# A change to a kernel

A Trainium2 kernel in Tile for eight cores. Each change is traced through the code before it is run; then its result is given, and at the end why.

## The inputs

From the reference program:

~~~python
D_MODEL = 1024
BATCH = 1
SEQ = 512
DEPTH = 1
CHUNK = 64
POOL_WINDOWS = (2, 4, 8, 16)
N_POOL_GROUPS = len(POOL_WINDOWS)
POOL_WIDTH = D_MODEL // 2
POOL_GROUP_DIM = POOL_WIDTH // N_POOL_GROUPS
SSM_HEAD_DIM = 64
SSM_WIDTH = 3 * D_MODEL // 2
SSM_HEADS = SSM_WIDTH // SSM_HEAD_DIM
SSM_GROUPS = 4
SSM_STATE = 128
CONV_WIDTH = 4
MIX_WIDTH = POOL_WIDTH + SSM_WIDTH
CONV_CHANNELS = SSM_WIDTH + 2 * SSM_GROUPS * SSM_STATE
IN_PROJ_WIDTH = POOL_WIDTH + SSM_WIDTH + CONV_CHANNELS + SSM_HEADS
D_FF = 2816
FFN_RES_WEIGHT = 0.5
N_SUBLAYERS = 3
NORM_EPS = 1e-5
kernel_name = "hybrid_pool_ssd_macaron_adaln_block"
_first_inputs = setup_float32
~~~

The reference program's inputs, by name, type and shape, before any split over the cores:

~~~text
x: bfloat16 [1, 512, 1024]
c: bfloat16 [1, 1024]
w_ada: bfloat16 [1, 1024, 9216]
b_ada: bfloat16 [1, 9216]
norm_g: bfloat16 [1, 3, 1024]
ffn1_in: bfloat16 [1, 1024, 5632]
ffn1_out: bfloat16 [1, 2816, 1024]
w_in: bfloat16 [1, 1024, 4632]
w_pool: bfloat16 [1, 4, 128, 128]
pool_scale: bfloat16 [1, 512]
conv_w: bfloat16 [1, 4, 2560]
conv_b: bfloat16 [1, 2560]
dt_bias: bfloat16 [1, 24]
a_log: bfloat16 [1, 24]
d_skip: bfloat16 [1, 24]
ssm_norm_g: bfloat16 [1, 1536]
w_out: bfloat16 [1, 2048, 1024]
ffn2_in: bfloat16 [1, 1024, 5632]
ffn2_out: bfloat16 [1, 2816, 1024]
final_g: bfloat16 [1024]
~~~

## The kernel

This version passes the check below. Parts that the changes do not touch are left out, as marked.

~~~python
import ml_dtypes
import numpy as np
import concourse.bass as bass
import concourse.tile as tile
from concourse import mybir
BF, F32 = mybir.dt.bfloat16, mybir.dt.float32
AF = mybir.ActivationFunctionType
ALU = mybir.AluOpType
AX = mybir.AxisListType
CORE8 = ("core_a", "core_b", "hbm")
GROUPS = [list(range(8))]
EPS = 1e-5
NH = 2
T = 256
J = 32
def input_shard_spec():
    return {
        "c": (None, CORE8),
        "w_ada": (None, CORE8, None),
        "ffn1_out": (None, CORE8, None),
        "ffn2_out": (None, CORE8, None),
        "w_pool": (None, ("core_a", "core_b"), None, "hbm"),
# ... lines 23 to 30 left out
    ident = np.eye(128, dtype=np.float32)
# ... lines 32 to 42 left out
        bands.append(np.concatenate([first, rest, prev], axis=1))
# ... lines 44 to 49 left out
def kernel(tc, ins, outs):
# ... lines 51 to 59 left out
    with ExitStack() as es:
        pool = es.enter_context(tc.sbuf_pool(name="sbuf", bufs=1))
        work = es.enter_context(tc.sbuf_pool(name="work", bufs=2))
        psum = es.enter_context(tc.psum_pool(name="psum", bufs=8))
        def pt(shape, dt, name):
            return pool.tile(shape, dt, name=name)
        def ps(dt=F32, cols=512):
            return psum.tile([128, cols], dt, name="ps", tag="ps")
        def bk(v):
            return v.unsqueeze(2).to_broadcast([128, 8, J])
        def bj(v):
            return v.unsqueeze(1).to_broadcast([128, 8, J])
        def b3(v, n):
            return v.unsqueeze(2).to_broadcast([128, 3, n])
        crow = pt([1, 128], BF, "crow")
        ADA_N = [16, 8, 24, 24]
        ADA_B = [0, 16, 24, 48]
        wa = [pt([128, 128 * n], BF, f"wa{i}") for i, n in enumerate(ADA_N)]
        x_sb = [pt([128, 2, 1024], BF, f"x{h}") for h in range(NH)]
        x_own = pt([64, 1024], BF, "x_own")
        rowsA = pt([104, 128], BF, "rowsA")
# ... lines 81 to 88 left out
        wtm = pt([128, 8, 387], BF, "wtm")
        wpool = pt([128, 64], BF, "wpool")
        wo = pt([128, 2, 1024], BF, "wo")
        w2, w2o = w1, w1o
        ident, upper, lower, ones, forbid = (tabs[:, a, :] for a in range(5))
        ada_r = [pt([128, 8, n], F32, f"ada_r{i}") for i, n in enumerate(ADA_N)]
        rs_r = [[pt([128, 8, T], BF, f"rs{s}{h}") for h in range(NH)] for s in range(2)] + [None]
        ag_r = [[pt([128, 8 * J, 8], BF, f"ag{s}{h}") for h in range(NH)] for s in range(2)]
        ss_r = [pt([128, 8, 2], F32, f"ss{h}") for h in range(NH)]
        LAST = [(0, 0, 32), (1, 0, 16), (1, 16, 16)]
        rs_r[2] = [pt([128, 8, 8 * n], BF, f"rs2{i}") for i, (_, _, n) in enumerate(LAST)]
        fin_r = [pt([4 * n, 8, 256], BF, f"fin{i}") for i, (_, _, n) in enumerate(LAST)]
        bufs = ada_r + sum(rs_r, []) + sum(ag_r, []) + ss_r + fin_r
        es.enter_context(tc.manual_schedule())
        cc = es.enter_context(tc.collective(replica_groups=GROUPS, shared_outs=[b[:] for b in bufs], sems=len(bufs)))
        sem_of = {id(b): s for b, s in zip(bufs, cc.sems)}
        def gather(dst, src, pattern="R p f -> S p R f", view=None):
            n = cc.remote_dma_broadcast_einops(dst[:] if view is None else view, src, remote_sem=sem_of[id(dst)], repeat=pattern)
            cc.wait_inc(sem_of[id(dst)], n, acquire=[dst[:]])
        def alltoall(dst, src):
            n = cc.remote_dma_broadcast_einops(dst[:], src, remote_sem=sem_of[id(dst)], rearrange="R p S f -> S p R f")
            cc.wait_inc(sem_of[id(dst)], n, acquire=[dst[:]])
        queue = []
        WINDOW = 4
        def sync_dep(inst, on, why):
            tc.add_manual_dep(inst.ins, on.ins.name, mybir.DependencyInfo(mybir.DependencyClass.Sync, mybir.DependencyReason.DATA), reason=why)
        def load(dst, src, behind=None, window=None):
            window = window or WINDOW
            i = nc.sync.dma_start(out=dst, in_=src)
            if behind is not None:
                sync_dep(i, behind, "load gate")
            elif len(queue) >= window:
                sync_dep(i, queue[-window], "load window")
            queue.append(i)
        w_ada = ins["w_ada"][0]
        def load_ada(i, parts, behind=None):
            n = 128 * ADA_N[i] // parts
            for q in range(parts):
                load(wa[i][:, q * n:q * n + n], w_ada[:, 128 * ADA_B[i] + q * n:128 * ADA_B[i] + q * n + n], behind)
                behind = None
        def load_x(h):
            load(x_sb[h][:], ins["x"][0, T * h:T * h + T, :].rearrange("(a p) d -> p a d", a=2))
        def load_ffn_in(dst, src, windows=(WINDOW,) * 8, pause=0, between=None):
            f = src[0].rearrange("(k p) (g f) -> p k g f", p=128, g=2)
            for i, (k, window) in enumerate(zip((0, 4, 1, 5, 2, 6, 3, 7), windows)):
                if between and i == pause:
                    between()
                load(dst[:, k, :].rearrange("p (g f) -> p g f", g=2), f[:, k, :, bass.ds(sp * 352, 352)], window=window)
        def load_ffn_out(dst, src):
            for k in range(2):
                load(dst[:, k, :], src[0, 128 * k:128 * k + 128, :])
            load(dst[0:96, 2, :], src[0, 256:352, :])
        wi = ins["w_in"][0].rearrange("(k p) f -> p k f", p=128)
        sg = sp // 2
        def load_w_in(dst, off, n, step):
            for k in range(0, 8, step):
                load(dst[:, k:k + step, :], wi[:, k:k + step, bass.ds(off, n)])
        def small_loads1():
            nc.gpsimd.dma_start(out=rowsA[0:72, :], in_=ins["b_ada"][0].rearrange("(m p) -> m p", p=128))
            nc.gpsimd.dma_start(out=rowsA[72:96, :], in_=ins["norm_g"][0].rearrange("s (m p) -> (s m) p", p=128))
            nc.gpsimd.dma_start(out=rowsA[96:104, :], in_=ins["final_g"].rearrange("(m p) -> m p", p=128))
            nc.gpsimd.dma_start(out=rowsB[20:21, :], in_=ins["ssm_norm_g"][:, 0:128])
            nc.gpsimd.dma_start(out=rowsB[21:22, 0:64], in_=ins["ssm_norm_g"][:, 128:192])
            nc.gpsimd.dma_start(out=rowsB[21:22, 64:128], in_=ins["pool_scale"][:, :])
        def small_loads2():
            cw, cb = ins["conv_w"][0], ins["conv_b"]
            xs0 = gp * 192
            bg = (gp // 2) * 128
            chan = [(xs0, 128), (xs0 + 128, 64), (bg + 1536, 128), (bg + 2048, 128)]
            for i, (o, n) in enumerate(chan):
                nc.gpsimd.dma_start(out=rowsB[4 * i:4 * i + 4, 0:n], in_=cw[:, bass.ds(o, n)])
                nc.gpsimd.dma_start(out=rowsB[16 + i:17 + i, 0:n], in_=cb[:, bass.ds(o, n)])
        def small_loads3():
            for i, nm in enumerate(("dt_bias", "a_log", "d_skip")):
                nc.gpsimd.dma_start(out=small[:, i, :], in_=ins[nm][:, :].to_broadcast([128, 3]))
            nc.gpsimd.dma_start(out=sel[:], in_=t_pair[bass.ds(gp, 1), :, :].rearrange("o p a -> (o p) a"))
            nc.gpsimd.dma_start(out=bands[:], in_=t_bands[bass.ds(gp // 2, 1), :, :].rearrange("o p (a b) -> (o p) a b", a=3))
# ... lines 166 to 176 left out
        WINDOW = 3
# ... lines 178 to 187 left out
        def late_loads(behind):
            wout = ins["w_out"][0]
            load(wo[:, 0, :], wout[bass.ds(sp * 192 + 512, 128), :], behind)
            load(wo[0:64, 1, :], wout[bass.ds(sp * 192 + 640, 64), :])
            load(wo[64:128, 1, :], wout[bass.ds(sp * 64, 64), :])
            load_ada(3, 3)
            load_ffn_in(w2, ins["ffn2_in"])
            load_ffn_out(w2o, ins["ffn2_out"])
        warm = pt([128, 512], BF, "warm")
        unit = pt([1, 1], BF, "unit")
        nc.vector.memset(unit[:], 1.0)
        nc.vector.memset(warm[:], 0.0)
        def spin(n):
            pw = psum.tile([128, 512], F32, name="ps", tag="ps")
            for _ in range(n):
                nc.tensor.matmul(pw[:, :], warm[:, 0:128], warm[:], start=True, stop=True)
        nc.scalar.preload_act_table(AF.Silu)
        csil = pt([128, 1], BF, "csil")
        spin(5)
        pc = psum.tile([128, 512], F32, name="ps", tag="ps")
        nc.tensor.matmul(pc[:, 0:1], crow[:, :], unit[:, :], start=True, stop=True)
        spin(3)
        modv = pt([128, 72], F32, "modv")
        gs = pt([128, 3, 8], F32, "gs")
        hgate = pt([128, 3, 8], F32, "hgate")
        cols = pt([128, 128], F32, "cols")
        def ada_send(i, copy=nc.scalar.copy):
            n = ADA_N[i]
            p = ps()
            for m in range(n):
                nc.tensor.matmul(p[:, m:m + 1], wa[i][:, m * 128:m * 128 + 128], csil[:], start=True, stop=True)
            part = work.tile([128, n], F32, name="part", tag=f"part{i}", bufs=1)
            copy(part[:], p[:, 0:n])
            gather(ada_r[i], part[:])
        def ada_recv(i):
            n, base = ADA_N[i], ADA_B[i]
            red = work.tile([128, n], F32, name="red", tag=f"red{i}", bufs=1)
            nc.vector.tensor_reduce(red[:], ada_r[i][:].rearrange("p r n -> p n r"), axis=AX.X, op=ALU.add)
            nc.vector.tensor_tensor(modv[:, base:base + n], red[:], cols[:, base:base + n], op=ALU.add)
        def shift(s, k):
            return modv[:, 24 * s + k:24 * s + k + 1]
        def make_gs(s):
            nc.vector.scalar_tensor_tensor(gs[:, s, :], modv[:, 24 * s + 8:24 * s + 16], 1.0, cols[:, 72 + 8 * s:80 + 8 * s], op0=ALU.add, op1=ALU.mult)
        def make_gate(s, f):
            nc.vector.tensor_scalar(hgate[:, s, :], modv[:, 24 * s + 16:24 * s + 24], f, None, op0=ALU.mult)
        def cols_a():
            p = ps(BF, 128)
            nc.tensor.transpose(p[:, 0:104], rowsA[:, :], ident[0:104, 0:104])
            nc.vector.tensor_copy(cols[:, 0:104], p[:, 0:104])
        def cols_b():
            p = ps(BF, 128)
            nc.tensor.transpose(p[:, 0:22], rowsB[:, :], ident[0:22, 0:22])
            nc.vector.tensor_copy(cols[:, 104:126], p[:, 0:22])
        def rsqrt_steps(src, count, n, res):
            v, y, e, r = (work.tile([128, n], F32, name=f"rs_{m}", tag=f"rs_{m}{n}") for m in "vyer")
            nc.vector.tensor_scalar(v[:], src, 64.0 / 9.0 / count, EPS * 64.0 / 9.0, op0=ALU.mult, op1=ALU.add)
            yield
            nc.vector.tensor_scalar(y[:].bitcast(mybir.dt.int32), v[:].bitcast(mybir.dt.int32), -0.5, 1597463007.0, op0=ALU.mult, op1=ALU.add)
            yield
            nc.vector.tensor_tensor(e[:], y[:], y[:], op=ALU.mult)
            yield
            nc.vector.tensor_tensor(e[:], e[:], v[:], op=ALU.mult)
            yield
            nc.vector.scalar_tensor_tensor(r[:], e[:], -10.0 / 3.0, e[:], op0=ALU.add, op1=ALU.mult)
            yield
            nc.vector.scalar_tensor_tensor(r[:], r[:], 5.0, y[:], op0=ALU.add, op1=ALU.mult)
            res.append(r)
        def rsqrt_of_mean(src, count, n):
            res = []
            for _ in rsqrt_steps(src, count, n, res):
                pass
            return res[0]
        hT1 = pt([128, 8, 2 * T], BF, "hT1")
        def norm1_pre(h):
            ssq = work.tile([128, 2], F32, name="ssq")
            xn = x_sb[h]
            junk = [hT1[:, 4 * a:4 * a + 4, T * h:T * h + T] for a in range(2)]
            xv = [xn[:, a, :].rearrange("p (k t) -> p k t", k=4) for a in range(2)]
            nc.scalar.activation(junk[0], xv[0], AF.Square, accum_out=ssq[:, 0:1])
            nc.vector.scalar_tensor_tensor(junk[1], xv[1], 1.0, xv[1], op0=ALU.mult, op1=ALU.mult, accum_out=ssq[:, 1:2])
            yield
            rstd = rsqrt_of_mean(ssq[:], 1024, 2)
            for a in range(2):
                yield
                nc.vector.tensor_scalar(xn[:, a, :], x_sb[h][:, a, :], rstd[:, a:a + 1], None, op0=ALU.mult)
        def norm1_t(h):
            xn = x_sb[h]
            banks = []
            for kk in range(2):
                p = psum.tile([128, 4, T], BF, name="ps", tag="ps")
                banks.append(p)
                for k4 in range(4):
                    k = 4 * kk + k4
                    for a in range(2):
                        nc.tensor.transpose(p[:, k4, a * 128:a * 128 + 128], xn[:, a, k * 128:k * 128 + 128], ident)
            return banks
        KORD = [0, 4, 1, 5, 2, 6, 3, 7]
        def norm1_evict(h, banks):
            for k in KORD:
                dst, src = hT1[:, k, T * h:T * h + T], banks[k // 4][:, k % 4, :]
                if k < 4:
                    nc.vector.tensor_scalar(dst, src, gs[:, 0, k:k + 1], shift(0, k), op0=ALU.mult, op1=ALU.add)
                else:
                    nc.scalar.activation(dst, src, AF.Identity, bias=shift(0, k), scale=gs[:, 0, k:k + 1])
                    yield
        MJ = [128, 128, 96]
        def swish_mul(u, j, pa, pb):
            m = MJ[j]
            sa = work.tile([128, T], F32, name="sa", bufs=3)
            nc.scalar.activation(sa[0:m, :], pa[0:m, 0:T], AF.Silu)
            nc.vector.tensor_tensor(u[0:m, j, :], sa[0:m, :], pb[0:m, 0:T], op=ALU.mult)
        def ffn_in_kouter(w, rhs, u):
            pa, pb = [ps() for _ in range(3)], [ps() for _ in range(3)]
            def mm(i, j):
                k = KORD[i]
                for dst, off in ((pa[j], 0), (pb[j], 352)):
                    nc.tensor.matmul(dst[0:MJ[j], 0:T], w[:, k, off + 128 * j:off + 128 * j + MJ[j]], rhs(k), start=i == 0, stop=i == 7)
            for i in range(6):
                for j in range(3):
                    mm(i, j)
                    yield
            for j in range(3):
                mm(6, j)
                mm(7, j)
                swish_mul(u, j, pa[j], pb[j])
                if j < 2:
                    yield
        def ffn_in(w, rhs, u):
            for j in range(3):
                m = MJ[j]
                pa, pb = ps(), ps()
                for dst, off in ((pa, 0), (pb, 352)):
                    for k in range(8):
                        nc.tensor.matmul(dst[0:m, 0:T], w[:, k, off + 128 * j:off + 128 * j + m], rhs(k), start=k == 0, stop=k == 7)
                        if k == 3:
                            yield
                    if off:
                        swish_mul(u, j, pa, pb)
                    yield
        def out_proj(s, h, ktiles, j0=0, nj=J):
            ys = work.tile([128, 8, 8, nj], BF, name="ys", tag=f"ys{nj}", bufs=2)
            nk = len(ktiles)
            for d0 in range(0, 8, 4):
                p = [ps() for _ in range(4)]
                def mm(d, i):
                    w, act = ktiles[i]
                    rhs = act.rearrange("p (s j) -> p s j", s=8)[:, :, j0:j0 + nj]
                    nc.tensor.matmul(p[d][:, 0:8 * nj], w[:, (d0 + d) * 128:(d0 + d) * 128 + 128], rhs, start=i == 0, stop=i == nk - 1)
                for i in range(nk - 1):
                    for d in range(4):
                        mm(d, i)
                for d in range(4):
                    mm(d, nk - 1)
                    dst, src, scale = ys[:, :, d0 + d, :], p[d][:, 0:8 * nj].rearrange("p (s j) -> p s j", s=8), hgate[:, s, d0 + d:d0 + d + 1]
                    if d % 2 == 0:
                        nc.vector.tensor_scalar(dst, src, scale, None, op0=ALU.mult)
                    else:
                        nc.scalar.activation(dst, src, AF.Copy, scale=scale)
                if d0 == 4:
                    alltoall(rs_r[s][h + (j0 > 0)], ys[:].rearrange("p s d j -> p s (d j)"))
                yield
        xT = [pt([128, 8, J], F32, f"xT{h}") for h in range(NH)]
        def own_xT():
            p = psum.tile([128, 8, 64], BF, name="ps", tag="ps")
            for k in range(8):
                nc.tensor.transpose(p[:, k, :], x_own[:, k * 128:k * 128 + 128], ident[0:64, 0:64])
            for h in range(NH):
                nc.vector.tensor_copy(xT[h][:], p[:, :, 32 * h:32 * h + 32])
        last_add = [None]
        def reduce_norm(src, x, nj, res, fine):
            p = ps()
            for r in range(8):
                nc.tensor.matmul(p[:, 0:8 * nj], ident, src[:, r, :], start=r == 0, stop=r == 7)
            last_add[0] = nc.vector.tensor_tensor(x, x, p[:, 0:8 * nj].rearrange("p (k j) -> p k j", k=8), op=ALU.add)
            sq = work.tile([128, 8, nj], BF, name="sq", tag=f"sq{nj}")
            nc.scalar.activation(sq[:], x, AF.Square)
            yield
            q = ps()
            for k in range(8):
                nc.tensor.matmul(q[:, 0:nj], ones, sq[:, k, :], start=k == 0, stop=k == 7)
            for _ in rsqrt_steps(q[:, 0:nj], 1024, nj, res):
                if fine:
                    yield
        def norm_gather(s, h, fine=False):
            res = []
            rn = reduce_norm(rs_r[s][h], xT[h][:], J, res, fine)
            next(rn)
            yield
            xg = work.tile([128, 8, J], F32, name="xg")
            nc.gpsimd.tensor_tensor(xg[:], xT[h][:], bk(gs[:, s + 1, :]), op=ALU.mult)
            yield from rn
            if fine:
                yield
            rstd = res[0]
            t1 = work.tile([128, 8, J], F32, name="t1")
            nc.vector.tensor_tensor(t1[:], xg[:], bj(rstd[:]), op=ALU.mult)
            if fine:
                yield
            hs = work.tile([128, J, 8], BF, name="hs", bufs=2)
            sh = modv[:, 24 * (s + 1):24 * (s + 1) + 8]
            nc.vector.tensor_tensor(hs[:].rearrange("p j k -> p k j"), t1[:], bk(sh), op=ALU.add)
            dst = ag_r[s][h]
            gather(dst, hs[:].rearrange("p j k -> p (j k)"), view=dst[:].rearrange("p (r j) k -> p r (j k)", r=8))
            yield
        conv_d = pt([128, 4, 4, 128], BF, "conv_d")
        smallf = pt([128, 3, 3], F32, "smallf")
# ... lines 394 to 396 left out
        CM = [(256, 128), (384, 64), (0, 128), (128, 128)]
# ... lines 398 to 404 left out
        neg_half = pt([128, 2], F32, "neg_half")
        yT = [pt([128, 2, T], BF, f"yT{h}") for h in range(NH)]
        def conv_diagonals(*which):
            for i in which:
                for tp in range(4):
                    nc.gpsimd.tensor_scalar(conv_d[:, i, tp, :], ident, cols[:, 104 + 4 * i + tp:105 + 4 * i + tp], 0.0, op0=ALU.mult, op1=ALU.add)
        def clear():
            nc.gpsimd.memset(dsk[:], 0.0)
            nc.gpsimd.memset(dsk_full[:], 0.0)
            nc.gpsimd.memset(neg_half[:], -0.5)
            for z in zf:
                nc.gpsimd.memset(z[:], 0.0)
            for i in range(4):
                nc.gpsimd.memset(cu[i][:, 0:3], 0.0)
        def mixer_consts():
            nc.vector.tensor_copy(smallf[:], small[:])
            for hd in range(3):
                q0 = 64 * (hd % 2)
                nc.vector.tensor_scalar(dsk[q0:q0 + 64, 64 * hd:64 * hd + 64], ident[q0:q0 + 64, q0:q0 + 64], smallf[q0:q0 + 64, 2, hd:hd + 1], 0.0, op0=ALU.mult, op1=ALU.add)
            for hd in range(2):
                q0 = 64 * hd
                nc.vector.tensor_scalar(dsk_full[q0:q0 + 64, q0:q0 + 64], ident[q0:q0 + 64, q0:q0 + 64], smallf[q0:q0 + 64, 2, hd:hd + 1], 0.0, op0=ALU.mult, op1=ALU.add)
        zf = [pt([128, 4 * (8 * n + 1)], BF, f"zf{i}") for i, (_, _, n) in enumerate(LAST)]
        keep = {0: {}, 1: {}}
        def mix_tm(h):
            hh = ag_r[0][h]
            dtr = keep[h]["dtr"] = work.tile([128, 2, 3], F32, name="dtr")
            for c in range(2):
                p = ps()
                for k in range(8):
                    nc.tensor.matmul(p[:, 0:323], hh[:, 128 * c:128 * c + 128, k], wtm[:, k, 0:323], start=k == 0, stop=k == 7)
                nc.vector.tensor_tensor(dtr[:, c, :], p[:, 128:131], smallf[:, 0, :], op=ALU.add)
                keep[h]["zcopy"] = nc.vector.tensor_copy(zu[:, 2 * h + c, :], p[:, 0:323])
                yield
        def exp_table():
            nc.scalar.preload_act_table_set("natural_log_exp_and_others")
        def make_negA():
            nc.scalar.activation(negA[:], smallf[:, 1, :], AF.Exp)
            nc.vector.tensor_scalar(negA[:], negA[:], -1.0, None, op0=ALU.mult)
        def mix_dt(h):
            d2 = keep[h]["dtr"][:].rearrange("p c h -> p (c h)")
            ab = work.tile([128, 6], F32, name="ab")
            nc.vector.scalar_tensor_tensor(ab[:], d2, -1.0, d2, op0=ALU.mult, op1=ALU.min)
            nc.scalar.activation(ab[:], ab[:], AF.Exp)
            nc.scalar.activation(ab[:], ab[:], AF.Ln, bias=1.0)
            yield
            dtv = work.tile([128, 6], F32, name="dtv")
            nc.vector.scalar_tensor_tensor(dtv[:], d2, 0.0, ab[:], op0=ALU.max, op1=ALU.add)
            av = work.tile([128, 2, 3], F32, name="av")
            nc.vector.tensor_tensor(av[:], dtv[:].rearrange("p (c h) -> p c h", c=2), negA[:].unsqueeze(1).to_broadcast([128, 2, 3]), op=ALU.mult)
            hl = work.tile([128, 2, 6], BF, name="hl")
            a6 = av[:].rearrange("p c h -> p (c h)")
            nc.vector.tensor_copy(hl[:, 0, :], a6)
            nc.vector.tensor_tensor(hl[:, 1, :], a6, hl[:, 0, :], op=ALU.subtract)
            yield
            eseg = work.tile([128, 2, 3, 128], BF, name="eseg")
            ee = work.tile([128, 3, 2, 3], F32, name="ee")
            keep[h].update(dtv=dtv, ee=ee, eseg=eseg)
            q = ps()
            for m, mat in enumerate((upper, lower, ones)):
                for l in range(2):
                    nc.tensor.matmul(q[:, 6 * m:6 * m + 6], mat, hl[:, l, :], start=l == 0, stop=l == 1)
            ncs = work.tile([128, 6], F32, name="ncs")
            nc.vector.tensor_scalar(ncs[:], q[:, 0:6], -1.0, None, op0=ALU.mult)
            for c in range(2):
                p = ps()
                nc.tensor.matmul(p[:, 0:384], ident, forbid.unsqueeze(1).to_broadcast([128, 3, 128]), start=True, stop=False, skip_group_check=True)
                for hd in range(3):
                    for l in range(2):
                        nc.tensor.matmul(p[:, 128 * hd:128 * hd + 128], hl[:, l, 3 * c + hd:3 * c + hd + 1].to_broadcast([128, 128]), upper, start=False, stop=hd == 2 and l == 1, skip_group_check=True)
                for hd in range(3):
                    nc.scalar.activation(eseg[:, c, hd, :], p[:, 128 * hd:128 * hd + 128], AF.Exp, bias=ncs[:, 3 * c + hd:3 * c + hd + 1])
            nc.scalar.activation(ee[:].rearrange("p a c h -> p (a c h)"), q[:, 0:18], AF.Exp)
        def mix_cm(h, order):
            hh = ag_r[0][h]
            qs = {}
            def mm(i):
                o, n = CM[i]
                p = ps()
                for k in range(8):
                    nc.tensor.matmul(p[0:n, 0:T], wcm[:, k, o:o + n], hh[:, :, k], start=k == 0, stop=k == 7)
                nc.vector.tensor_copy(cu[i][0:n, 3 + T * h:3 + T * h + T], p[0:n, 0:T])
            def conv(i):
                n = CM[i][1]
                qs[i] = ps()
                q = qs[i][0:n, 0:T]
                for tp in range(4):
                    nc.tensor.matmul(q, conv_d[0:n, i, tp, 0:n], cu[i][0:n, T * h + tp:T * h + tp + T], start=tp == 0, stop=tp == 3)
            keep[h]["qs"] = qs
            for what, i in ((o[0], int(o[1])) for o in order.split()):
                (mm if what == "m" else conv)(i)
                yield
        def silu_table():
            nc.scalar.preload_act_table(AF.Silu)
        def silu(h, *which):
            qs = keep[h]["qs"]
            for i in which:
                n = CM[i][1]
                nc.scalar.activation(cx[i][0:n, T * h:T * h + T], qs[i][0:n, 0:T], AF.Silu, bias=cols[0:n, 120 + i:121 + i])
        def gates(h):
            nc.scalar.activation(gz[:, 2 * h:2 * h + 2, :], zu[:, 2 * h:2 * h + 2, 131:323], AF.Silu)
        def pool_branch(h):
            pp = ps()
            for c in range(2):
                ch = 2 * h + c
                nc.tensor.matmul(pp[:, 128 * c:128 * c + 128], zu[:, ch, 0:128], bands[:, 0 if ch == 0 else 1, :], start=True, stop=ch == 0)
                if ch > 0:
                    nc.tensor.matmul(pp[:, 128 * c:128 * c + 128], zu[:, ch - 1, 0:128], bands[:, 2, :], start=False, stop=True)
            pl = work.tile([128, T], BF, name="pl")
            nc.scalar.copy(pl[:], pp[:, 0:T])
            yield
            pm = ps()
            nc.tensor.matmul(pm[64:128, 0:T], wpool[:], pl[:], start=True, stop=True)
            nc.vector.tensor_scalar(yT[h][64:128, 1, :], pm[64:128, 0:T], cols[64:128, 125:126], None, op0=ALU.mult)
        def ssd(h):
            dtv, ee, eseg = (keep[h][n] for n in ("dtv", "ee", "eseg"))
            ssq = work.tile([128, 2], F32, name="yssq")
            y2 = keep[h]["y2"] = work.tile([128, 2, 192], F32, name="y2")
            toks = [slice(128 * ch, 128 * ch + 128) for ch in (2 * h, 2 * h + 1)]
            mTs, xds, bts, xdds, yos = {}, {}, {}, {}, {}
            def heads(t):
                return t.rearrange("p (h q) -> p h q", h=3)
            def previous(c):
                po = ps()
                nc.tensor.matmul(po[:, 0:192], cx[3][:, toks[c]], st_b[:, 2 * h + c, :], start=True, stop=True)
                yos[c] = work.tile([128, 3, 64], BF, name="yo")
                nc.vector.tensor_tensor(yos[c][:], heads(po[:, 0:192]), b3(ee[:, 0, c, :], 64), op=ALU.mult)
            def decayed(c):
                nc.gpsimd.tensor_tensor(heads(st_d[:, c, :]), heads(st_f[:]), b3(ee[:, 2, c, :], 64), op=ALU.mult)
            for c in range(2):
                p = ps()
                nc.tensor.matmul(p[:, 0:128], cx[2][:, toks[c]], cx[3][:, toks[c]], start=True, stop=True)
                sm = work.tile([128, 128], BF, name="sm")
                nc.scalar.copy(sm[:], p[:, 0:128])
                mTs[c] = work.tile([128, 3, 128], BF, name="mT")
                nc.vector.tensor_tensor(mTs[c][:], eseg[:, c, :, :], sm[:].unsqueeze(1).to_broadcast([128, 3, 128]), op=ALU.mult)
            for c in range(2):
                if 2 * h + c < 3:
                    pbt = psum.tile([128, 128], BF, name="ps", tag="ps")
                    nc.tensor.transpose(pbt[:], cx[2][:, toks[c]], ident)
                    bts[c] = work.tile([128, 128], BF, name="bt")
# ... lines 546 to 550 left out
            for c in range(2):
                px = psum.tile([128, 192], BF, name="ps", tag="ps")
                nc.tensor.transpose(px[:, 0:128], cx[0][:, toks[c]], ident)
                nc.tensor.transpose(px[:, 128:192], cx[1][0:64, toks[c]], ident[0:64, 0:64])
                xds[c] = work.tile([128, 3, 64], BF, name="xd")
                nc.vector.tensor_tensor(xds[c][:], heads(px[:, 0:192]), b3(dtv[:, 3 * c:3 * c + 3], 64), op=ALU.mult)
                if 2 * h + c < 3:
                    xdds[c] = work.tile([128, 3, 64], BF, name="xdd")
                    nc.gpsimd.tensor_tensor(xdds[c][:], xds[c][:], b3(ee[:, 1, c, :], 64), op=ALU.mult)
            yield
            for c in range(2):
# ... lines 562 to 581 left out
                junk = work.tile([128, 192], BF, name="junky")
# ... lines 583 to 590 left out
        def group_norm(h):
            ms = work.tile([128, 2], F32, name="msy")
            for c in range(2):
                tmp = work.tile([128, 8], F32, name="tmp")
                nc.vector.scalar_tensor_tensor(tmp[:], ss_r[h][:, :, c], 1.0 / 384, sel[:], op0=ALU.mult, op1=ALU.mult, accum_out=ms[:, c:c + 1])
            rstd = work.tile([128, 2], F32, name="rstdy")
            nc.vector.tensor_scalar(ms[:], ms[:], EPS, None, op0=ALU.add)
            nc.gpsimd.tensor_tensor(rstd[:], ms[:], neg_half[:], op=ALU.pow)
            y2 = keep[h]["y2"]
            y3 = work.tile([128, 2, 192], BF, name="y3")
            for c in range(2):
                nc.vector.tensor_scalar(y3[:, c, :], y2[:, c, :], rstd[:, c:c + 1], None, op0=ALU.mult)
            yield
            p, q = (psum.tile([128, T], BF, name="ps", tag="ps") for _ in range(2))
            for c in range(2):
                nc.tensor.transpose(q[0:64, 128 * c:128 * c + 128], y3[:, c, 128:192], ident)
                nc.tensor.transpose(p[:, 128 * c:128 * c + 128], y3[:, c, 0:128], ident)
            nc.vector.tensor_scalar(yT[h][0:64, 1, :], q[0:64, :], cols[0:64, 125:126], None, op0=ALU.mult)
            if h == 0:
                nc.vector.tensor_scalar(yT[h][:, 0, :], p[:], cols[:, 124:125], None, op0=ALU.mult)
            else:
                nc.scalar.activation(yT[h][:, 0, :], p[:], AF.Copy, scale=cols[:, 124:125])
            yield
        def final(i, fine=False):
            h, j0, nj = LAST[i]
            res = []
            x = xT[h][:, :, j0:j0 + nj]
            rn = reduce_norm(rs_r[2][i], x, nj, res, fine)
            next(rn)
            xg = work.tile([128, 8, nj], F32, name="xg", tag=f"xg{nj}")
            nc.gpsimd.tensor_tensor(xg[:], x, cols[:, 96:104].unsqueeze(2).to_broadcast([128, 8, nj]), op=ALU.mult)
            yield
            yield from rn
            if fine:
                yield
            z = zf[i][:].rearrange("p (c x) -> p c x", c=4)[:, :, 0:8 * nj].rearrange("p c (k j e) -> p c k j e", k=2, e=4)[:, :, :, :, 0]
            nc.vector.tensor_tensor(z, xg[:].rearrange("p (c k) j -> p c k j", c=4), res[0][:].unsqueeze(1).unsqueeze(1).to_broadcast([128, 4, 2, nj]), op=ALU.mult)
            yield
            p = ps()
            n = 4 * nj
            for k in range(2):
                for c in range(4):
                    nc.tensor.matmul(p[0:n, 128 * k:128 * k + 128], zf[i][:, (2 * c + k) * n:(2 * c + k) * n + n], ident, start=c == 0, stop=c == 3)
            ot = work.tile([n, 256], BF, name="ot", tag=f"ot{nj}", bufs=2)
            nc.vector.tensor_copy(ot[:], p[0:n, 0:256])
            gather(fin_r[i], ot[:])
            yield
            rows = out[0, T * h:T * h + T, :].rearrange("t d -> (t d)").rearrange("(r x f) -> x r f", r=8, f=256)
            o = nc.sync.dma_start(out=rows[4 * j0:4 * j0 + n], in_=fin_r[i][:])
            if i == 0:
                sync_dep(o, last_add[0], "behind the last exchange")
        def ffn_kt(w, u):
            return [(w[:, 0, :], u[:, 0, :]), (w[:, 1, :], u[:, 1, :]), (w[0:96, 2, :], u[0:96, 2, :])]
        def mix_kt(h):
            return [(wo[:, 1, :], yT[h][:, 1, :]), (wo[:, 0, :], yT[h][:, 0, :])]
        def new_u():
            return work.tile([128, 3, T], BF, name="u", bufs=2)
        def step(g, n=1):
            for _ in range(n):
                next(g, None)
        def run(g):
            for _ in g:
                pass
# ... lines 654 to 683 left out
        run(norm1_evict(1, norm1_t(1)))
        run(g)
        g = ffn_in_kouter(w1, lambda k: hT1[:, k, T:2 * T], u1)
        x00 = norm_gather(0, 0, True)
        step(g, 6)
        ada_send(2)
        cols_b()
# ... lines 691 to 693 left out
        step(g, 2)
        step(x00)
        ada_recv(2)
        make_gs(1)
        make_gate(1, 1.0)
        step(g, 6)
        step(x00, 6)
        step(g, 2)
        step(x00)
        run(g)
        run(x00)
        conv_diagonals(2, 3)
        exp_table()
        make_negA()
        run(out_proj(0, 1, ffn_kt(w1o, u1)))
        conv_diagonals(0, 1)
        tm0, dt0, cm0, pb0, x01 = mix_tm(0), mix_dt(0), mix_cm(0, "m2 m3 c2 m0 c3 m1 c0 c1"), pool_branch(0), norm_gather(0, 1, True)
        run(tm0)
        late_loads(keep[0]["zcopy"])
        step(dt0)
        step(cm0)
        step(dt0)
        step(x01)
        run(dt0)
        silu_table()
        step(cm0)
        step(x01, 8)
        run(x01)
        step(cm0, 2)
        silu(0, 2)
        step(cm0, 2)
        silu(0, 3)
        s0, tm1, cm1, pb1, gn0 = ssd(0), mix_tm(1), mix_cm(1, "m2 m3 c2 c3 m0 m1 c0 c1"), pool_branch(1), group_norm(0)
        step(s0)
        step(cm0)
        silu(0, 0)
        run(cm0)
        silu(0, 1)
        step(pb0)
        gates(0)
        exp_table()
# ... lines 735 to 756 left out
        ada_recv(3)
        make_gs(2)
        make_gate(2, 0.5)
        s1, x10, gn1 = ssd(1), norm_gather(1, 0, True), group_norm(1)
        step(cm1)
        step(s1)
        step(cm1, 2)
        silu(1, 0)
        step(pb1)
        run(pb1)
        step(x10)
        run(cm1)
        silu(1, 1)
        gates(1)
        step(x10, 3)
        step(s1)
        run(x10)
        run(s1)
        spin(6)
        step(gn1)
        v0, v1 = new_u(), new_u()
        g = ffn_in(w2, lambda k: ag_r[1][0][:, :, k], v0)
        x11 = norm_gather(1, 1)
        step(g, 3)
        step(gn1)
        run(gn1)
        step(g)
        run(out_proj(1, 1, mix_kt(1)))
        step(g, 4)
        step(x11)
        step(g, 2)
        step(x11)
        run(g)
        run(out_proj(2, 0, ffn_kt(w2o, v0)))
        g = ffn_in(w2, lambda k: ag_r[1][1][:, :, k], v1)
        f0, f1, f2 = final(0), final(1, True), final(2, True)
        step(g, 6)
        step(f0)
        step(g, 2)
        step(f0)
        run(g)
        step(f0)
        run(out_proj(2, 1, ffn_kt(w2o, v1), 0, 16))
        run(out_proj(2, 1, ffn_kt(w2o, v1), 16, 16))
        spin(6)
        step(f1)
        step(f2)
        run(f0)
        for _ in range(8):
            step(f1)
            step(f2)
        step(f1)
        spin(1)
        step(f2)
        run(f1)
        run(f2)
~~~

## The check

Each version is built for the chip and then run in the instruction-level simulator with its race detector on. The run must end, and the outputs must be finite and agree with the reference within bounds. A version can fail by a data race, a semaphore race, a deadlock, NaN or inf, wrong values, a read of memory that it has not written, or a refusal by the build. The simulator fills memory that was never written with NaN and refuses most reads of bytes that still belong to an earlier tile. Tile gives a tile its slot at its first write; tiles of one tag take their slots in the order in which the code first writes them, while other ready work may be reordered; a deadlock over slots is found when the kernel is built.

## Change 1, to the kernel above

~~~diff
--- before.py
+++ after.py
@@ -89,6 +89,7 @@
         wtm = pt([128, 8, 387], BF, "wtm")
         wpool = pt([128, 64], BF, "wpool")
         wo = pt([128, 2, 1024], BF, "wo")
+        bias2 = pt([128, 6], F32, "bias2")
         w2, w2o = w1, w1o
         ident, upper, lower, ones, forbid = (tabs[:, a, :] for a in range(5))
         ada_r = [pt([128, 8, n], F32, f"ada_r{i}") for i, n in enumerate(ADA_N)]
@@ -98,7 +99,8 @@
         LAST = [(0, 0, 32), (1, 0, 16), (1, 16, 16)]
         rs_r[2] = [pt([128, 8, 8 * n], BF, f"rs2{i}") for i, (_, _, n) in enumerate(LAST)]
         fin_r = [pt([4 * n, 8, 256], BF, f"fin{i}") for i, (_, _, n) in enumerate(LAST)]
-        bufs = ada_r + sum(rs_r, []) + sum(ag_r, []) + ss_r + fin_r
+        rr = [pt([128, 8, J], F32, f"rr{h}") for h in range(NH)]
+        bufs = rr + ada_r + sum(rs_r, []) + sum(ag_r, []) + ss_r + fin_r
         es.enter_context(tc.manual_schedule())
         cc = es.enter_context(tc.collective(replica_groups=GROUPS, shared_outs=[b[:] for b in bufs], sems=len(bufs)))
         sem_of = {id(b): s for b, s in zip(bufs, cc.sems)}
@@ -195,7 +197,11 @@
             load_ffn_out(w2o, ins["ffn2_out"])
         warm = pt([128, 512], BF, "warm")
         unit = pt([1, 1], BF, "unit")
+        eps_hl = pt([1, 2, J], BF, "eps_hl")
         nc.vector.memset(unit[:], 1.0)
+        eps_hi = float(ml_dtypes.bfloat16(1024 * EPS))
+        nc.vector.memset(eps_hl[:, 0, :], eps_hi)
+        nc.vector.memset(eps_hl[:, 1, :], 1024 * EPS - eps_hi)
         nc.vector.memset(warm[:], 0.0)
         def spin(n):
             pw = psum.tile([128, 512], F32, name="ps", tag="ps")
@@ -233,30 +239,24 @@
         def cols_a():
             p = ps(BF, 128)
             nc.tensor.transpose(p[:, 0:104], rowsA[:, :], ident[0:104, 0:104])
-            nc.vector.tensor_copy(cols[:, 0:104], p[:, 0:104])
+            nc.vector.tensor_copy(cols[:, 0:72], p[:, 0:72])
+            nc.vector.tensor_scalar(cols[:, 72:104], p[:, 72:104], 12.0, None, op0=ALU.mult)
         def cols_b():
             p = ps(BF, 128)
             nc.tensor.transpose(p[:, 0:22], rowsB[:, :], ident[0:22, 0:22])
             nc.vector.tensor_copy(cols[:, 104:126], p[:, 0:22])
-        def rsqrt_steps(src, count, n, res):
-            v, y, e, r = (work.tile([128, n], F32, name=f"rs_{m}", tag=f"rs_{m}{n}") for m in "vyer")
-            nc.vector.tensor_scalar(v[:], src, 64.0 / 9.0 / count, EPS * 64.0 / 9.0, op0=ALU.mult, op1=ALU.add)
-            yield
-            nc.vector.tensor_scalar(y[:].bitcast(mybir.dt.int32), v[:].bitcast(mybir.dt.int32), -0.5, 1597463007.0, op0=ALU.mult, op1=ALU.add)
+        def rsqrt_steps(v, m, n, res):
+            y, e, r = (work.tile([m, n], F32, name=f"rs_{a}", tag=f"rs_{a}{m}_{n}") for a in "yer")
+            nc.vector.tensor_scalar(y[:].bitcast(mybir.dt.int32), v.bitcast(mybir.dt.int32), -0.5, 1597463007.0, op0=ALU.mult, op1=ALU.add)
             yield
             nc.vector.tensor_tensor(e[:], y[:], y[:], op=ALU.mult)
             yield
-            nc.vector.tensor_tensor(e[:], e[:], v[:], op=ALU.mult)
+            nc.vector.tensor_tensor(e[:], e[:], v, op=ALU.mult)
             yield
             nc.vector.scalar_tensor_tensor(r[:], e[:], -10.0 / 3.0, e[:], op0=ALU.add, op1=ALU.mult)
             yield
             nc.vector.scalar_tensor_tensor(r[:], r[:], 5.0, y[:], op0=ALU.add, op1=ALU.mult)
             res.append(r)
-        def rsqrt_of_mean(src, count, n):
-            res = []
-            for _ in rsqrt_steps(src, count, n, res):
-                pass
-            return res[0]
         hT1 = pt([128, 8, 2 * T], BF, "hT1")
         def norm1_pre(h):
             ssq = work.tile([128, 2], F32, name="ssq")
@@ -266,7 +266,11 @@
             nc.scalar.activation(junk[0], xv[0], AF.Square, accum_out=ssq[:, 0:1])
             nc.vector.scalar_tensor_tensor(junk[1], xv[1], 1.0, xv[1], op0=ALU.mult, op1=ALU.mult, accum_out=ssq[:, 1:2])
             yield
-            rstd = rsqrt_of_mean(ssq[:], 1024, 2)
+            nc.vector.tensor_scalar(ssq[:], ssq[:], 1024 * EPS, None, op0=ALU.add)
+            res = []
+            for _ in rsqrt_steps(ssq[:], 128, 2, res):
+                pass
+            rstd = res[0]
             for a in range(2):
                 yield
                 nc.vector.tensor_scalar(xn[:, a, :], x_sb[h][:, a, :], rstd[:, a:a + 1], None, op0=ALU.mult)
@@ -312,18 +316,35 @@
                 swish_mul(u, j, pa[j], pb[j])
                 if j < 2:
                     yield
-        def ffn_in(w, rhs, u):
+        def ffn_in(w, rhs, u, rinv, bias):
             for j in range(3):
                 m = MJ[j]
-                pa, pb = ps(), ps()
-                for dst, off in ((pa, 0), (pb, 352)):
+                ab = []
+                for off in (0, 352):
+                    p = ps()
                     for k in range(8):
-                        nc.tensor.matmul(dst[0:m, 0:T], w[:, k, off + 128 * j:off + 128 * j + m], rhs(k), start=k == 0, stop=k == 7)
+                        nc.tensor.matmul(p[0:m, 0:T], w[:, k, off + 128 * j:off + 128 * j + m], rhs(k), start=k == 0, stop=k == 7)
                         if k == 3:
                             yield
-                    if off:
-                        swish_mul(u, j, pa, pb)
+                    t = work.tile([128, T], F32, name="t_ab", bufs=3)
+                    nc.vector.tensor_tensor(t[0:m, :], p[0:m, 0:T], rinv[0:m, :], op=ALU.mult)
+                    ab.append(t)
+                    if off == 0:
+                        sa = work.tile([128, T], F32, name="sa", bufs=3)
+                        nc.scalar.activation(sa[0:m, :], t[0:m, :], AF.Silu, bias=bias[0:m, 2 * j:2 * j + 1])
+                    else:
+                        nc.vector.scalar_tensor_tensor(u[0:m, j, :], t[0:m, :], bias[0:m, 2 * j + 1:2 * j + 2], sa[0:m, :], op0=ALU.add, op1=ALU.mult)
                     yield
+        def shift_bias():
+            sh = work.tile([128, 8], BF, name="sh")
+            nc.vector.tensor_copy(sh[:], modv[:, 48:56])
+            p = ps()
+            for j in range(3):
+                m = MJ[j]
+                for g in range(2):
+                    for k in range(8):
+                        nc.tensor.matmul(p[0:m, 2 * j + g:2 * j + g + 1], w2[:, k, 352 * g + 128 * j:352 * g + 128 * j + m], sh[:, k:k + 1], start=k == 0, stop=k == 7)
+            nc.vector.tensor_copy(bias2[:], p[:, 0:6])
         def out_proj(s, h, ktiles, j0=0, nj=J):
             ys = work.tile([128, 8, 8, nj], BF, name="ys", tag=f"ys{nj}", bufs=2)
             nk = len(ktiles)
@@ -354,40 +375,51 @@
             for h in range(NH):
                 nc.vector.tensor_copy(xT[h][:], p[:, :, 32 * h:32 * h + 32])
         last_add = [None]
-        def reduce_norm(src, x, nj, res, fine):
+        def reduce_add(src, x, nj):
             p = ps()
             for r in range(8):
                 nc.tensor.matmul(p[:, 0:8 * nj], ident, src[:, r, :], start=r == 0, stop=r == 7)
             last_add[0] = nc.vector.tensor_tensor(x, x, p[:, 0:8 * nj].rearrange("p (k j) -> p k j", k=8), op=ALU.add)
             sq = work.tile([128, 8, nj], BF, name="sq", tag=f"sq{nj}")
             nc.scalar.activation(sq[:], x, AF.Square)
-            yield
+            return sq
+        def sum_squares(sq, nj):
             q = ps()
+            for l in range(2):
+                nc.tensor.matmul(q[:, 0:nj], ones[0:1, :], eps_hl[:, l, 0:nj], start=l == 0, stop=False)
             for k in range(8):
-                nc.tensor.matmul(q[:, 0:nj], ones, sq[:, k, :], start=k == 0, stop=k == 7)
-            for _ in rsqrt_steps(q[:, 0:nj], 1024, nj, res):
-                if fine:
-                    yield
-        def norm_gather(s, h, fine=False):
+                nc.tensor.matmul(q[:, 0:nj], ones, sq[:, k, :], start=False, stop=k == 7)
+            return q
+        def norm_gather(h):
             res = []
-            rn = reduce_norm(rs_r[s][h], xT[h][:], J, res, fine)
-            next(rn)
-            yield
-            xg = work.tile([128, 8, J], F32, name="xg")
-            nc.gpsimd.tensor_tensor(xg[:], xT[h][:], bk(gs[:, s + 1, :]), op=ALU.mult)
-            yield from rn
-            if fine:
+            sq = reduce_add(rs_r[0][h], xT[h][:], J)
+            yield
+            xg = work.tile([128, 8, J], F32, name="xg", bufs=1)
+            nc.gpsimd.tensor_tensor(xg[:], xT[h][:], bk(gs[:, 1, :]), op=ALU.mult)
+            q = sum_squares(sq, J)
+            for _ in rsqrt_steps(q[:, 0:J], 128, J, res):
                 yield
-            rstd = res[0]
-            t1 = work.tile([128, 8, J], F32, name="t1")
-            nc.vector.tensor_tensor(t1[:], xg[:], bj(rstd[:]), op=ALU.mult)
-            if fine:
+            yield
+            t1 = work.tile([128, 8, J], F32, name="t1", bufs=1)
+            nc.vector.tensor_tensor(t1[:], xg[:], bj(res[0][:]), op=ALU.mult)
+            yield
+            hs = work.tile([128, J, 8], BF, name="hs", bufs=2)
+            nc.vector.tensor_tensor(hs[:].rearrange("p j k -> p k j"), t1[:], bk(modv[:, 24:32]), op=ALU.add)
+            gather_tokens(ag_r[0][h], hs)
+            yield
+        def gather_tokens(dst, hs):
+            gather(dst, hs[:].rearrange("p j k -> p (j k)"), view=dst[:].rearrange("p (r j) k -> p r (j k)", r=8))
+        def scaled_gather(h):
+            res = []
+            sq = reduce_add(rs_r[1][h], xT[h][:], J)
+            hs = work.tile([128, J, 8], BF, name="hs", bufs=2)
+            nc.vector.tensor_tensor(hs[:].rearrange("p j k -> p k j"), xT[h][:], bk(gs[:, 2, :]), op=ALU.mult)
+            gather_tokens(ag_r[1][h], hs)
+            yield
+            q = sum_squares(sq, J)
+            for _ in rsqrt_steps(q[:, 0:J], 128, J, res):
                 yield
-            hs = work.tile([128, J, 8], BF, name="hs", bufs=2)
-            sh = modv[:, 24 * (s + 1):24 * (s + 1) + 8]
-            nc.vector.tensor_tensor(hs[:].rearrange("p j k -> p k j"), t1[:], bk(sh), op=ALU.add)
-            dst = ag_r[s][h]
-            gather(dst, hs[:].rearrange("p j k -> p (j k)"), view=dst[:].rearrange("p (r j) k -> p r (j k)", r=8))
+            gather(rr[h], res[0][:])
             yield
         conv_d = pt([128, 4, 4, 128], BF, "conv_d")
         smallf = pt([128, 3, 3], F32, "smallf")
@@ -416,7 +448,9 @@
                 nc.gpsimd.memset(z[:], 0.0)
             for i in range(4):
                 nc.gpsimd.memset(cu[i][:, 0:3], 0.0)
+        quads = pt([128, J], F32, "quads")
         def mixer_consts():
+            nc.vector.tensor_reduce(quads[:], ident.rearrange("p (j c) -> p j c", c=4), axis=AX.X, op=ALU.add)
             nc.vector.tensor_copy(smallf[:], small[:])
             for hd in range(3):
                 q0 = 64 * (hd % 2)
@@ -510,7 +544,7 @@
                 nc.tensor.matmul(pp[:, 128 * c:128 * c + 128], zu[:, ch, 0:128], bands[:, 0 if ch == 0 else 1, :], start=True, stop=ch == 0)
                 if ch > 0:
                     nc.tensor.matmul(pp[:, 128 * c:128 * c + 128], zu[:, ch - 1, 0:128], bands[:, 2, :], start=False, stop=True)
-            pl = work.tile([128, T], BF, name="pl")
+            pl = work.tile([128, T], BF, name="pl", bufs=1)
             nc.scalar.copy(pl[:], pp[:, 0:T])
             yield
             pm = ps()
@@ -611,28 +645,28 @@
             else:
                 nc.scalar.activation(yT[h][:, 0, :], p[:], AF.Copy, scale=cols[:, 124:125])
             yield
-        def final(i, fine=False):
+        def final(i):
             h, j0, nj = LAST[i]
+            n = 4 * nj
             res = []
             x = xT[h][:, :, j0:j0 + nj]
-            rn = reduce_norm(rs_r[2][i], x, nj, res, fine)
-            next(rn)
-            xg = work.tile([128, 8, nj], F32, name="xg", tag=f"xg{nj}")
-            nc.gpsimd.tensor_tensor(xg[:], x, cols[:, 96:104].unsqueeze(2).to_broadcast([128, 8, nj]), op=ALU.mult)
-            yield
-            yield from rn
-            if fine:
-                yield
+            sq = reduce_add(rs_r[2][i], x, nj)
             z = zf[i][:].rearrange("p (c x) -> p c x", c=4)[:, :, 0:8 * nj].rearrange("p c (k j e) -> p c k j e", k=2, e=4)[:, :, :, :, 0]
-            nc.vector.tensor_tensor(z, xg[:].rearrange("p (c k) j -> p c k j", c=4), res[0][:].unsqueeze(1).unsqueeze(1).to_broadcast([128, 4, 2, nj]), op=ALU.mult)
-            yield
+            nc.vector.tensor_tensor(z, x.rearrange("p (c k) j -> p c k j", c=4), cols[:, 96:104].rearrange("p (c k) -> p c k", c=4).unsqueeze(3).to_broadcast([128, 4, 2, nj]), op=ALU.mult)
+            yield
+            q = sum_squares(sq, nj)
             p = ps()
-            n = 4 * nj
             for k in range(2):
                 for c in range(4):
                     nc.tensor.matmul(p[0:n, 128 * k:128 * k + 128], zf[i][:, (2 * c + k) * n:(2 * c + k) * n + n], ident, start=c == 0, stop=c == 3)
+            v = work.tile([n, 1], F32, name="v", tag=f"v{nj}")
+            own = work.tile([n, nj], F32, name="own", tag=f"own{nj}")
+            nc.vector.scalar_tensor_tensor(own[:], q[0:n, 0:nj], 1.0, quads[0:n, 0:nj], op0=ALU.mult, op1=ALU.mult, accum_out=v[:])
+            yield
+            for _ in rsqrt_steps(v[:], n, 1, res):
+                yield
             ot = work.tile([n, 256], BF, name="ot", tag=f"ot{nj}", bufs=2)
-            nc.vector.tensor_copy(ot[:], p[0:n, 0:256])
+            nc.vector.tensor_scalar(ot[:], p[0:n, 0:256], res[0][:], None, op0=ALU.mult)
             gather(fin_r[i], ot[:])
             yield
             rows = out[0, T * h:T * h + T, :].rearrange("t d -> (t d)").rearrange("(r x f) -> x r f", r=8, f=256)
@@ -684,7 +718,7 @@
         run(norm1_evict(1, norm1_t(1)))
         run(g)
         g = ffn_in_kouter(w1, lambda k: hT1[:, k, T:2 * T], u1)
-        x00 = norm_gather(0, 0, True)
+        x00 = norm_gather(0)
         step(g, 6)
         ada_send(2)
         cols_b()
@@ -697,7 +731,7 @@
         make_gs(1)
         make_gate(1, 1.0)
         step(g, 6)
-        step(x00, 6)
+        step(x00, 5)
         step(g, 2)
         step(x00)
         run(g)
@@ -707,7 +741,7 @@
         make_negA()
         run(out_proj(0, 1, ffn_kt(w1o, u1)))
         conv_diagonals(0, 1)
-        tm0, dt0, cm0, pb0, x01 = mix_tm(0), mix_dt(0), mix_cm(0, "m2 m3 c2 m0 c3 m1 c0 c1"), pool_branch(0), norm_gather(0, 1, True)
+        tm0, dt0, cm0, pb0, x01 = mix_tm(0), mix_dt(0), mix_cm(0, "m2 m3 c2 m0 c3 m1 c0 c1"), pool_branch(0), norm_gather(1)
         run(tm0)
         late_loads(keep[0]["zcopy"])
         step(dt0)
@@ -717,7 +751,7 @@
         run(dt0)
         silu_table()
         step(cm0)
-        step(x01, 8)
+        step(x01, 7)
         run(x01)
         step(cm0, 2)
         silu(0, 2)
@@ -757,7 +791,7 @@
         ada_recv(3)
         make_gs(2)
         make_gate(2, 0.5)
-        s1, x10, gn1 = ssd(1), norm_gather(1, 0, True), group_norm(1)
+        s1, x10, gn1 = ssd(1), scaled_gather(0), group_norm(1)
         step(cm1)
         step(s1)
         step(cm1, 2)
@@ -768,45 +802,44 @@
         run(cm1)
         silu(1, 1)
         gates(1)
-        step(x10, 3)
+        step(s1)
+        step(x10, 2)
         step(s1)
         run(x10)
         run(s1)
-        spin(6)
+        shift_bias()
+        spin(4)
+        v0, v1 = new_u(), new_u()
+        g = ffn_in(w2, lambda k: ag_r[1][0][:, :, k], v0, rr[0][:].rearrange("p r j -> p (r j)"), bias2)
+        x11 = scaled_gather(1)
+        step(g)
         step(gn1)
-        v0, v1 = new_u(), new_u()
-        g = ffn_in(w2, lambda k: ag_r[1][0][:, :, k], v0)
-        x11 = norm_gather(1, 1)
-        step(g, 3)
+        step(g)
         step(gn1)
         run(gn1)
         step(g)
         run(out_proj(1, 1, mix_kt(1)))
-        step(g, 4)
+        step(g, 7)
         step(x11)
-        step(g, 2)
-        step(x11)
+        step(g)
+        run(x11)
         run(g)
         run(out_proj(2, 0, ffn_kt(w2o, v0)))
-        g = ffn_in(w2, lambda k: ag_r[1][1][:, :, k], v1)
-        f0, f1, f2 = final(0), final(1, True), final(2, True)
-        step(g, 6)
+        g = ffn_in(w2, lambda k: ag_r[1][1][:, :, k], v1, rr[1][:].rearrange("p r j -> p (r j)"), bias2)
+        f0, f1, f2 = final(0), final(1), final(2)
+        step(g, 7)
         step(f0)
-        step(g, 2)
-        step(f0)
+        step(g)
+        step(f0, 7)
         run(g)
-        step(f0)
         run(out_proj(2, 1, ffn_kt(w2o, v1), 0, 16))
         run(out_proj(2, 1, ffn_kt(w2o, v1), 16, 16))
         spin(6)
         step(f1)
         step(f2)
         run(f0)
-        for _ in range(8):
+        for _ in range(7):
             step(f1)
             step(f2)
-        step(f1)
-        spin(1)
-        step(f2)
         run(f1)
         run(f2)
~~~

### Trace

1. The hunks, in the diff's order.
 - `bias2` [128,6] F32 and `rr` (two [128,8,32] F32) are new; `rr` heads `bufs`, so there are two more semaphores.
 - `eps_hl` [1,2,32] BF is memset on the Vector engine.
 - `cols_a` scales columns 72:104 by 12.
 - `rsqrt_steps` loses tile `v`, takes an AP, and has new tags. `norm1_pre` adds 1024·EPS to `ssq` in place.
 - `ffn_in` multiplies by `rinv`, adds `bias`, and uses tag `t_ab` with 3 buffers.
 - `shift_bias` is new: one `ps` bank, `w2`, `sh`, `bias2`.
 - `reduce_norm` splits into `reduce_add` and `sum_squares`. `norm_gather` covers s=0 only, and `scaled_gather` sends `hs`, then `rr`.
 - `quads` [128,32] is new, and `pl` gets one buffer.
 - `final` scales after the transposing matmuls.
 - The step schedule at the end changes.

2. Does the new scale keep the values? The old code fed v = (64/9)·m, with m the mean square plus eps, and obtained 1/sqrt(m), so the routine yields (8/3)/sqrt(v). The new v is 1024·m, which gives 1/(12·sqrt(m)). The factor 12 on columns 72:104 reaches `norm_g` (72:96) through `make_gs` and `final_g` (96:104) through `final`. All four uses agree numerically.

3. Is `sum_squares` a legal group? `ones[0:1, :]` is a [1,128] stationary operand and `eps_hl[:, l, 0:nj]` is [1,nj], so the output is [128,nj]. Only l=0 has `start`; l=1 and k=0..7 accumulate, and k=7 stops. Both `eps_hl` halves are memset early. The values sum to 0.01024 with the bf16 remainder held in the second half. The following Vector instructions read `v` from PSUM at 4-byte width, and `e*v` has only one PSUM input, which the Trainium skill's PSUM page allows.

4. Space, in bytes per partition with small tiles rounded to 32. Growth: `rr` 2048, `t_ab` 3072, `eps_hl` and `quads` 256, `bias2` 32, `sh` 64, new rsqrt tags for one column 384, `v` 128, `own` 384: 6368. Removed: one `xg` 1024, one `t1` 1024, one `pl` 512, the `xg32` and `xg16` pairs 3072, `rs_v` tags 448, `rs_*16` 384: 6464. The kernel does not grow.

5. Does the `rr` exchange have its order? `gather(rr[h], res[0][:])` sends [128,32] to [128,8,32], the same form as `ada_r`, with its own semaphore and `acquire=[dst[:]]`. `run(x10)` precedes the first `ffn_in`, and `run(x11)` precedes the second. Flattened, `rr` is token 32r+j, matching the `(r j)` view of `ag_r`. The order is held by the acquire.

6. Can `ps` slots block? The first new `ffn_in` has four yields per j. Three steps run before `run(out_proj(1, 1, ...))`, so its second bank is half accumulated while `out_proj` writes four banks, evicts them, and writes four more. Seven other slots serve four at a time, and earlier releases come from evictions that do not depend on the held bank. A strict ring would clash, but `ffn_in_kouter` already holds six banks over `ada_send(2)`, `cols_b` and `x00`, which a ring of eight could not serve. The slots come from free ones, so no cycle appears here.

7. `final` has yields after z, after `own`, four in `rsqrt_steps`, and one after the gather: seven. f0 gets 1+7=8 calls, so its store is issued before f1 starts, and `last_add[0]` is f0's own add. The dependency "behind the last exchange" becomes weaker. Is that a race? The store still reads `fin_r[0]` after its acquire, and the add is earlier than the store, so only timing shifts.

8. Does `own` pick the right sum? `quads[p,j]` is 1 for p//4=j, from reducing identity groups of 4. Output row 4j+c of the matmul belongs to token j; for n=64, nj=16 the slice `quads[0:64,0:16]` fits. All rows of q hold the same sums, so `accum_out` gives that token's sum. The caller of `mixer_consts` is left out; its other outputs are needed much earlier than `final`.

9. `ffn_in` operands: `t[0:m]` is written before Silu reads it, and `sa` is written at off=0 before the off=352 instruction reads it. m is 128, 128, 96, and every slice in `ffn_in` is cut to m. `bias[0:m, ...]` never reads rows 96:128 of columns 4 and 5.

10. Who writes what `shift_bias` copies? The matmuls write `p[0:m, 2 * j + g:2 * j + g + 1]`:
 - j=0: rows 0:128 of columns 0 and 1.
 - j=1: rows 0:128 of columns 2 and 3.
 - j=2: m=`MJ[2]`=96, so rows 0:96 of columns 4 and 5.
 The copy is `nc.vector.tensor_copy(bias2[:], p[:, 0:6])`, all 128 rows. Rows 96:128 of columns 4 and 5 are 64 words that this tile never wrote.

11. Could another effect write those words? A 96-row output covers quadrants 0 to 2. By the Trainium skill's page on PSUM, `first_mm` clears bits, not data, and only in the quadrants written; quadrant 3 is touched only by j=0 and j=1, in columns 0 to 3. No memset covers the bank. The `ps` tag has been through its eight slots many times, with full-height tiles such as `spin` and `out_proj` writing all 128 rows and these columns, so the words belong to an earlier tile. A never-written bank would hold NaN instead.

12. Does it matter that step 9 shows the copied words unused? The copy itself reads them, and the check refuses such a read of bytes still belonging to an earlier tile, whatever is done with the result. No schedule alters this: the missing rows are missing from the shapes.

13. Remaining: `sh` is written from `modv[:, 48:56]` after `ada_recv(3)`, and `w2` comes from `late_loads`. `scaled_gather` reads `gs[:, 2, :]` after `make_gs(2)`. `norm_gather` still reads `gs[:, 1, :]` on its second call, as before, and `modv[:, 24:32]` later.

14. Weighing: arithmetic, space, exchanges and slots close. The one fault is the full-height copy in `shift_bias`, certain on every schedule and met before the second FFN. The forecast is a refused read of another tile's bytes. The residual doubt is that the dead rows might be tolerated.

Verdict before the run: it reads memory that it has not written, or goes out of bounds (chance of passing: 8 in 100).

### Result

The version read memory that it had not written, or went out of bounds.

~~~text
concourse.bass_interp.WorkerFailure: Worker process crashed during simulation: 1 (exit code 1), 2 (exit code 1), 3 (exit code 1), 4 (exit code 1), 5 (exit code 1), 6 (exit code 1), 7 (exit code 1), 8 (exit code 1)
Worker 1 raised RuntimeError: Attempt to read data for psum tensor ps_1336 (id: 111) accessed memory that's potentially conflicting with
- ps_1214 (line 577, id: 96)
(The other workers' errors are in this exception's `raised`, and on stderr.)
~~~

## Trying a fix

Steps 10 to 12 found it. The refused tensor ps_1336 is the bank of `shift_bias`, read by `tensor_copy(bias2[:], p[:, 0:6])`; line 577 and id 96 belong to the earlier tile ps_1214. The repair must copy only written words: columns 0:4 at full height, columns 4:6 over 96 rows.

~~~diff
--- before.py
+++ after.py
@@ -345,5 +345,6 @@
                     for k in range(8):
                         nc.tensor.matmul(p[0:m, 2 * j + g:2 * j + g + 1], w2[:, k, 352 * g + 128 * j:352 * g + 128 * j + m], sh[:, k:k + 1], start=k == 0, stop=k == 7)
-            nc.vector.tensor_copy(bias2[:], p[:, 0:6])
+            nc.vector.tensor_copy(bias2[:, 0:4], p[:, 0:4])
+            nc.vector.tensor_copy(bias2[0:96, 4:6], p[0:96, 4:6])
         def out_proj(s, h, ktiles, j0=0, nj=J):
             ys = work.tile([128, 8, 8, nj], BF, name="ys", tag=f"ys{nj}", bufs=2)
~~~

Both copies now read exactly the rows that the matmuls wrote. Rows 96:128 of `bias2` columns 4 and 5 stay unwritten, but `ffn_in` reads only `bias[0:m]` with m = 96 there. No tile, bank or byte is added. What remains is a fault that the refusal hid, in the second FFN, the `rr` exchange or `final`; their shapes, counts and scale factors close on a recount, so a pass is likely. Chance of passing: 85 in 100.

The patched version passed the check.

The pass confirms that the full-height copy was the refused read and that no second fault that the check can find lay behind it; the patched version was not run on a chip. The patch cures the fault: both copies read only written words. It gives up nothing of the change and costs one more Vector instruction. Another place to mend would be a memset of `p[:, 0:6]` ahead of the matmuls, which no run tested.

## Why change 1 failed

The rule is the checker's, stated in the check: most reads of bytes still belonging to an earlier tile are refused, this copy's among them, whatever becomes of the value. Before the change no such copy existed: `ffn_in` evacuated its banks only as `pa[0:m, 0:T]` and `pb[0:m, 0:T]`.

On a chip the code shows no harm: the copy would carry 64 stale words into elements that nothing reads. Only the checker objects.

The trace in hindsight. Step 10 decided it with the row count per column. Steps 11 and 12, which hold, turned it into a refused read of another tile's bytes rather than NaN, and step 9 holds in finding those rows unused. Step 4's sums recount as stated, 6368 against 6464. Step 8 rested on the left-out call of `mixer_consts`, and step 6 on an inference about free slots; the patched version shares both and passed, which settles those doubts for this check.

To carry over. When several matmul outputs of different heights are packed into columns of one PSUM tile and evacuated by one copy, compare the rows written in each column with the rows the copy reads, even if the extra rows are never used. The same comparison is due for any instruction that may read more of a reused tile than was written into it.
